# A change to a kernel

A Trainium2 kernel in Tile. Each change is traced through the code before it is run; then its result is given, and at the end why.

## The inputs

From the reference program:

~~~python
D_MODEL = 1024
BATCH = 1
SEQ = 512
DEPTH = 1
MIX_WIDTH = D_MODEL
GMLP_WIDTH = MIX_WIDTH // 2
RWKV_WIDTH = MIX_WIDTH - GMLP_WIDTH
HEAD_DIM = 64
GMLP_HEADS = GMLP_WIDTH // HEAD_DIM
RWKV_HEADS = RWKV_WIDTH // HEAD_DIM
CHUNK = 128
DECAY_LORA = 32
ICLR_LORA = 32
GATE_LORA = 96
RWKV_PROJ = 3 * RWKV_WIDTH + DECAY_LORA + ICLR_LORA + GATE_LORA
IN_WIDTH = 2 * GMLP_WIDTH + RWKV_PROJ
N_GROUPS = 4
EXPERTS_PER_GROUP = 8
N_EXPERTS = N_GROUPS * EXPERTS_PER_GROUP
TOP_K = 2
EXPERT_HIDDEN = 512
MOE_BLOCK = 128
RMS_EPS = 1e-6
LN_EPS = 1e-5
GN_EPS = 64e-5
DEPTH_2 = 2
PLE_DIM = 256
N_EVEN = (DEPTH_2 + 1) // 2
N_ODD = DEPTH_2 // 2
SSD_HEADS = 16
SSD_HEAD_DIM = 64
SSD_INNER = SSD_HEADS * SSD_HEAD_DIM
SSD_GROUPS = 2
SSD_HPG = SSD_HEADS // SSD_GROUPS
SSD_STATE = 128
SSD_CONV = 4
SSD_CHUNK = 128
SSD_XBC = SSD_INNER + 2 * SSD_GROUPS * SSD_STATE
SC_DIM = 1024
SC_CONV = 3
MIX_IN = SSD_INNER + SSD_XBC + SSD_HEADS + 3 * SC_DIM
MIX_OUT = SSD_INNER + SC_DIM
def setup_inputs(seed=0):
    out = dict(first_inputs(seed))
    for name, value in second_inputs(seed + 1).items():
        if name != "x":
            out[name + "_2"] = value
    return out
def setup_inputs(seed=0):
    import zlib
    import numpy as np
    out = dict(_drawn_inputs(seed))
    spreads = {}
    factors = {'ada_b': 4.974,
     'norm1_g': 3.462,
     'gmlp_ln_w': 7.621,
     'gmlp_ln_b': 29.05,
     'gmlp_bs': 3.46,
     'rwkv_w2': 6.962,
     'rwkv_a0': 2.727,
     'rwkv_k_k': 26.138,
     'rwkv_k_a': 5.449,
     'rwkv_gn_w': 27.071,
     'rwkv_gn_b': 46.335,
     'norm2_g': 3.524,
     'router_group_b': 8.0,
     'router_expert_b': 22.628,
     'ssd_conv_b_2': 8.0,
     'ssd_d_2': 4.399,
     'ssd_norm_w_2': 29.595,
     'b_qkv_2': 8.0,
     'attn_sinks_2': 8.0,
     'b_o_2': 5.052,
     'b_ple_gate_2': 8.0}
    for name, (base, spread) in spreads.items():
        noise = np.random.default_rng([zlib.crc32(name.encode()), seed]).standard_normal(out[name].shape)
        drawn = base * np.exp(spread * noise) if base else spread * noise
        out[name] = jnp.asarray(drawn.astype(out[name].dtype))
    for name, factor in factors.items():
        out[name] = (out[name] * factor).astype(out[name].dtype)
    return out
~~~

## The kernel

This version passes the check below. Parts that the changes do not touch are left out, as marked.

~~~python
import math
from contextlib import ExitStack
from itertools import zip_longest
import numpy as np
import concourse.bass as bass
import concourse.tile as tile
from concourse import mybir
F32 = mybir.dt.float32
F32R = mybir.dt.float32r
BF16 = mybir.dt.bfloat16
I32 = mybir.dt.int32
U32 = mybir.dt.uint32
AF = mybir.ActivationFunctionType
OP = mybir.AluOpType
AX = mybir.AxisListType
PSUM = bass.MemoryType.PSUM
T = 512
WT = 1024
D = 1024
DC = D // 128
# ... lines 21 to 38 left out
WIN_GROUPS = [np.arange(_zr + 1536, _zr + 1664), np.arange(_zr + 1568, _zr + 1696)]
for _j in range(4):
    WIN_GROUPS += [np.arange(_zr + o + 128 * _j, _zr + o + 128 * _j + 128) for o in (0, 512, 1024)]
WIN_GROUPS += [np.arange(512 + 256 * _j, 768 + 256 * _j) for _j in range(2)]
WIN_GROUPS += [np.arange(128 * _j, 128 * _j + 128) for _j in range(4)]
# ... lines 44 to 46 left out
def pack_cols(w, groups):
# ... lines 48 to 53 left out
    return np.concatenate(out, axis=1)
CONST = {}
def _const_array(which):
    p = np.arange(128)[:, None]
    q = np.arange(128)[None, :]
    ph, q64 = p % 64, np.arange(64)[None, :]
    row = lambda v: np.broadcast_to(np.asarray(v, np.float32)[None, :], (128, len(v)))
    if which == "c0":
        parts = [("ident", (p == q)), ("ones", np.ones((128, 128))), ("su", (p <= q))]
    elif which == "c1":
        parts = [
            ("bd", (p // 64 == q // 64)),
            ("i64", (ph == q64)),
            ("mu64", (ph < q64)),
            ("mui64", (ph <= q64)),
        ]
        for s in (2, 4, 8, 16, 32):
            parts.append((f"lv{s}", (ph // (2 * s) == q64 // (2 * s)) & (ph % (2 * s) >= s) & (q64 % (2 * s) < s)))
        parts.append(("lv1", ph // 2 == q64 // 2))
        parts.append(("cstart", np.broadcast_to(np.arange(T)[None, :] % 64 != 0, (128, T))))
    elif which == "c2":
# ... lines 75 to 81 stand in the diff
            ("tok", np.arange(4)[None, :] * 128 + p),
        ]
    elif which == "c3":
        j = np.arange(256)[None, :]
        parts = [("band", np.where((j >= p + 1) & (j <= p + 128), 0.0, -1.0e30))]
    n = 0
    for name, a in parts:
        CONST[name] = (which, n, a.shape[1])
        n += a.shape[1]
    return np.concatenate([np.asarray(a, np.float32) for _, a in parts], axis=1)
CONSTS = {n: _const_array(n) for n in ("c0", "c1", "c2", "c3")}
QPERM = np.concatenate([np.arange(64 * h, 64 * h + 64) for c_ in range(2) for i_ in range(4)
                        for h in (8 * c_ + i_, 8 * c_ + 4 + i_)])
def lay_out(inp):
    a = {k: np.asarray(v) for k, v in inp.items()}
    f = {}
    def pv(v):
        return np.asarray(v).reshape(-1, 128).T
    mu = a["rwkv_mu"][0]
    cols = {
# ... lines 102 to 107 left out
        "conv_b": pv(a["ssd_conv_b_2"]), "dskip": pv(np.repeat(a["ssd_d_2"][0], 64)), "ssd_g": pv(a["ssd_norm_w_2"]),
# ... lines 109 to 116 left out
    f["pv"] = np.concatenate([cols[n] for n in PV], axis=1)
# ... lines 118 to 121 left out
    f["wa2"] = np.concatenate([a["rwkv_w2"][0], a["rwkv_a2"][0]], axis=0)
    f["g2"] = a["rwkv_g2"][0]
    f["ln_rows"] = np.concatenate([a["gmlp_ln_w"], a["gmlp_ln_b"]], axis=1)
# ... lines 125 to 127 left out
    f["w_out_a"] = pack_cols(wo[:WOUT_A * 128], [np.arange(m * 128, m * 128 + 128) for m in range(8)])
    f["w_out_b"] = wo[WOUT_A * 128:]
    f["rw"] = np.concatenate([a["router_group_w"][0], a["router_expert_w"][0]], axis=1)
    f["rb"] = np.concatenate([a["router_group_b"], a["router_expert_b"]], axis=1).T
# ... lines 132 to 135 left out
    f["w_mix"] = np.concatenate([wm[:, :2560], wm[:, 2576:]], axis=1)
    f["rows2"] = np.concatenate([a["ssd_dt_bias_2"], a["ssd_a_log_2"], a["attn_sinks_2"], a["b_qkv_2"][:, 1280:]], axis=1)
    f["w_omix"] = a["w_out_mix_2"][0]
    wq = a["w_qkv_2"][0]
    f["w_qkv"] = np.concatenate([wq[:, QPERM], wq[:, 1024:]], axis=1)
# ... lines 141 to 144 left out
    return {k: np.ascontiguousarray(v) for k, v in f.items()}
class Core:
# ... lines 147 to 159 left out
    def c(self, n):
        w, o, m = CONST[n]
        return self.cst[w][:, o:o + m]
# ... lines 163 to 165 left out
    def open_x(self):
        self.xs = ExitStack()
        self.xp = self.xs.enter_context(self.tc.tile_pool(name="xp", bufs=1, side="right", reuse_waits="tile"))
        self.x = self.xp.tile([128, DC, T], F32, name="x")
    def close_x(self):
        self.xs.close()
    def banks(self, **n):
# ... lines 173 to 176 left out
        self.psp = {k: self.psx.enter_context(self.tc.tile_pool(name="ps_" + k, bufs=v, space=PSUM))
                    for k, v in n.items()}
    def weights(self, es, raw, hi, lo):
        self.raw, self.hip, self.lop = ([es.enter_context(self.tc.tile_pool(name=n, bufs=b, reuse_waits="tile"))]
                                        for n, b in (("raw", raw), ("hip", hi), ("lop", lo)))
    def mm(self):
        return self.psp["mm"].tile([128, T], F32, name="mm")
    def aux(self, tag="aux"):
        return self.psp[tag].tile([128, T], F32, name=tag)
# ... lines 186 to 210 left out
    def mm3(self, ps, w, xh, xl, start, stop):
        nc = self.nc
        h, l = w
        nc.tensor.matmul(ps, h, xh, start=start, stop=False)
        nc.tensor.matmul(ps, h, xl, start=False, stop=False)
        nc.tensor.matmul(ps, l, xh, start=False, stop=stop)
    def split(self, src, xh, xl):
        self.nc.scalar.activation(xh, src, AF.Copy)
        self.nc.vector.tensor_tensor(xl, src, xh, op=OP.subtract)
    def linear(self, ws, x, evac, k_outer=False):
        n = ws[0][0].shape[1]
        nm = n // 128
        K = len(ws)
        sl = lambda w, m: (w[0][:, m * 128:(m + 1) * 128], w[1][:, m * 128:(m + 1) * 128])
        if k_outer:
            ps = [self.mm() for _ in range(nm)]
# ... lines 227 to 231 left out
        else:
            for m in range(nm):
                ps = self.mm()
# ... lines 235 to 248 left out
class Weave:
    HOP = 0.15
    def __init__(self):
        self.now, self.done, self.tasks, self.beats, self.free = 0.0, set(), [], [], dict(v=0.0, a=0.0)
    def add(self, name, gen, after=(), pace=None, lead=0.0):
# ... lines 254 to 256 left out
    def then(self, ops):
        at = self.now
        for op in ops.split():
            at = max(at + self.HOP, self.free[op[0]]) + float(op[1:])
            self.free[op[0]] = at
        return at + self.HOP if ops else at
# ... lines 263 to 292 left out
def rms(K, t, xs, out):
    nc, c = K.nc, K.c
    ss = K.aux()
    for k in range(DC):
        sq = t(k % 2)
        nc.scalar.activation(sq, xs[k], AF.Square)
        nc.tensor.matmul(ss, c("ones"), sq, start=(k == 0), stop=(k == DC - 1))
    v = t(2)
    nc.vector.tensor_scalar(v, ss, 1.0 / D, 1e-6, op0=OP.mult, op1=OP.add)
    r = K.rsqrt(v, t(3), t(0))
    for k in range(DC):
        nc.vector.tensor_tensor(out(k), xs[k], r, op=OP.mult)
def modulate(K, xs, gname, mod, sh, sc, out):
    nc = K.nc
    G = K.cp.tile([128, DC], F32, name="nG")
    nc.vector.scalar_tensor_tensor(G, mod[:, sc * 8:sc * 8 + 8], 1.0, K.pv(gname), op0=OP.add, op1=OP.mult)
    for k in range(DC):
# ... lines 310 to 316 left out
def first(K, dbg):
    tc, nc, A = K.tc, K.nc, K.A
    K.banks(mm=2, aux=2, inv=1, ix=1, it=1, seq=1)
# ... lines 320 to 324 left out
    rw = er.enter_context(tc.tile_pool(name="rw", bufs=1))
    rw2 = er.enter_context(tc.tile_pool(name="rw2", bufs=3))
# ... lines 327 to 333 left out
    for h in range(2):
        for i in range(4):
            k = 4 * h + i
            xt = act.tile([128, T], F32, name="xl")
# ... lines 338 to 340 left out
    def ada_rows(c0):
        ps = [K.mm(), K.mm()]
# ... lines 343 to 348 left out
        row = K.wtile(K.lop, F32, "wlo")
        for i in range(2):
            nc.scalar.activation(row[:1, i * 512:(i + 1) * 512], ps[i][:1], AF.Copy)
        pt = K.aux()
        for i in range(8):
            nc.tensor.matmul(pt[:, i:i + 1], row[:1, i * 128:(i + 1) * 128], c("ones")[:1, :1], start=True, stop=True)
        o = c0 // 128
        nc.vector.tensor_tensor(mod[:, o:o + 8], pt[:, :8], pv("ada_b")[:, o:o + 8], op=OP.add)
# ... lines 357 to 365 left out
        ps = K.aux()
# ... lines 367 to 376 left out
    for xn in modulate(K, xin, "norm1_g", mod, 0, 1, lambda k: nt_(k % 2)):
        xh = act.tile([128, T], F32R, name="xh")
        xl = act.tile([128, T], F32R, name="xl")
        K.split(xn, xh, xl)
        h.append((xh, xl))
# ... lines 382 to 412 left out
        nc.scalar.activation(out, ps, AF.Copy, scale=omm[:, col - o:col - o + 1])
# ... lines 414 to 422 left out
    ps = [K.mm(), K.mm()]
# ... lines 424 to 434 left out
    def lin_pair(j):
        for m in range(3):
            ws = take()
            ps = K.mm()
# ... lines 439 to 449 left out
    mb = lambda n, w=8: c(n)[:, None, :].to_broadcast([128, w, 64])
    ST = {}
    def prod(l, r, same=False, bank="aux"):
        ps = K.aux(bank)
# ... lines 454 to 458 left out
        ps = K.aux()
# ... lines 460 to 464 left out
    def rwkv_a(j):
        r, k, v = Z[j, 0], Z[j, 1], Z[j, 2]
        js = slice(j * 128, (j + 1) * 128)
        ps = K.aux()
        nc.tensor.matmul(ps, wa2[:32, js], lx[:32], start=True, stop=True)
        sg = t("sg")
        nc.scalar.activation(sg, ps, AF.Sigmoid, bias=pv("w0", j))
        yield 0.43, "", "a1.85"
        ps = K.aux()
        nc.tensor.matmul(ps, wa2[32:64, js], lx[32:64], start=True, stop=True)
        a = t("a")
        nc.scalar.activation(a, ps, AF.Sigmoid, bias=pv("a0", j))
# ... lines 477 to 484 left out
        nc.vector.tensor_tensor(c8(dm), c8(cs), c8(cs)[:, :, 31:32].to_broadcast([128, 8, 64]), op=OP.subtract)
# ... lines 486 to 488 left out
        ps = K.aux()
# ... lines 490 to 493 left out
        ri = K.rsqrt(sq, t("e1"), bt)
# ... lines 495 to 501 left out
        nc.vector.tensor_tensor(kk, kk, ri, op=OP.mult)
# ... lines 503 to 540 left out
        ps = K.aux()
        nc.tensor.matmul(ps, c("bd"), k2, start=True, stop=True)
        bon = keep("bon")
        nc.vector.tensor_tensor(bon, ps, v, op=OP.mult)
# ... lines 545 to 548 left out
        U, y1 = keep("U"), rw2.tile([128, T], F32, name="q_y1", bufs=4)
        nc.scalar.activation(U, prod(aak, vt), AF.Copy)
        yield 1.28, "", "a0.5"
        nc.scalar.activation(y1, prod(vt, ark), AF.Copy)
        yield 1.28, "", "a0.5"
        ST[j].update(art=art, bon=bon, btt=btt, S=S, arb=arb, U=U, y1=y1, fc=fc)
    def rwkv_inv(j):
# ... lines 556 to 559 left out
        ps = prod(nt, c("i64"), same=True, bank="inv")
# ... lines 561 to 563 left out
        px, pt = K.aux("ix"), K.aux("it")
        for o, i in ((px, X), (pt, XT)):
# ... lines 566 to 571 left out
        for sz in (2, 4, 8, 16, 32):
# ... lines 573 to 580 left out
            grow(pt, P, XT, sz == 32)
            nc.scalar.activation(XT, pt, AF.Copy)
# ... lines 583 to 611 left out
    def rwkv_out(j):
# ... lines 613 to 615 left out
        py = K.aux()
# ... lines 617 to 624 left out
        y = q["y1"]
        nc.vector.tensor_tensor(y, py, y, op=OP.add)
        ps = K.aux()
# ... lines 628 to 632 left out
        ps = K.aux()
        nc.tensor.matmul(ps, c("bd"), sq, start=True, stop=True)
        nc.vector.tensor_scalar(sq, ps, 1.0 / 64, 64e-5, op0=OP.mult, op1=OP.add)
        ri = K.rsqrt(sq, rw.tile([128, T], F32, name="o_ri"))
        yield 0.85, "v0.4 a1.8 v0.6 v0.66 v0.66"
        nc.vector.tensor_tensor(y, y, ri, op=OP.mult)
        nc.vector.tensor_scalar(y, y, pv("gn_w", j), pv("gn_b", j), op0=OP.mult, op1=OP.add)
        nc.vector.tensor_tensor(y, y, q["bon"], op=OP.add)
        ps = K.aux()
        nc.tensor.matmul(ps, g2[:, js], lg, start=True, stop=True)
        nc.vector.tensor_tensor(y, y, ps, op=OP.mult)
    vn = []
    def gmlp_v(q):
        wv = take()
        for b in range(4):
            ps = K.mm()
            bs = slice(b * 128, (b + 1) * 128)
            for k in range(8):
                xh, xl = h[k]
                wh, wl = wv[k]
                nc.tensor.matmul(ps[:, :256], xh[:, bs], wh, start=(k == 0), stop=False)
                nc.tensor.matmul(ps[:, :256], xl[:, bs], wh, start=False, stop=False)
                nc.tensor.matmul(ps[:, :256], xh[:, bs], wl, start=False, stop=(k == 7))
# ... lines 656 to 672 left out
    def gmlp_u():
        lnr = [t("dm"), t("e1")]
        r_ = A["ln_rows"]
        for i in range(2):
            nc.gpsimd.dma_start(lnr[i], bass.AP(tensor=r_.tensor, offset=r_.offset + i * 512, ap=[[0, 128], [1, 512]]))
# ... lines 678 to 681 left out
        for i in range(2):
            w3 = wsT[i].rearrange("p (h t) -> p h t", t=128)
            nc.gpsimd.dma_start(w3, A["gmlp_wsT"][:, 4 * i:4 * i + 4, :])
            nc.vector.tensor_tensor(w3, w3, c("su")[:, None, :].to_broadcast([128, 4, 128]), op=OP.mult)
        bst = t("kt")
        bs_ = A["gmlp_bs"]
        for s in range(2):
            nc.gpsimd.dma_start(bst[s * 64:(s + 1) * 64].rearrange("p (j t) -> p j t", t=128),
                                bass.AP(tensor=bs_.tensor, offset=bs_.offset + s * 128,
                                        ap=[[0, 64], [256, 4], [1, 128]]))
        for m in range(4):
            ws = take()
            ps = K.mm()
# ... lines 695 to 707 left out
            nc.vector.tensor_tensor(g.rearrange("p (b t) -> p b t", b=4), pm.rearrange("p (b t) -> p b t", b=4),
                                    bst[:, None, m * 128:(m + 1) * 128].to_broadcast([128, 4, 128]), op=OP.add)
# ... lines 710 to 714 left out
    def fin(i, y):
        xh = act.tile([128, T], F32R, name="xh")
        xl = act.tile([128, T], F32R, name="xl")
        K.split(y, xh, xl)
        yT[i] = (xh, xl)
    def add_x(m, ps):
        nc.vector.scalar_tensor_tensor(K.x[:, m, :], ps, mod[:, 16 + m:17 + m], K.x[:, m, :], op0=OP.mult, op1=OP.add)
    def out_a():
        for m in range(8):
            ws = take()
            ps = K.mm()
# ... lines 726 to 731 left out
        after = [DENSE[i - 1] for i in [DENSE.index(n)] if i] + dict(L2=["A0"], L3=["A1"], u=["A3"]).get(n, [])
# ... lines 733 to 744 left out
    for k in range(DC):
        nc.sync.dma_start(K.x[:, k, :], A["xT"][128 * k:128 * k + 128, :])
    w.run("O1")
    fin(4, ST[0]["y1"])
    fin(5, ST[1]["y1"])
# ... lines 750 to 752 left out
    fin(6, ST[2]["y1"])
    fin(7, ST[3]["y1"])
    wb = [take()[0], take()[0]]
    K.banks(mm=4, aux=4)
    K.ss = K.aux()
# ... lines 758 to 762 left out
    for m in range(8):
        ps = K.mm()
        ms = slice(m * 128, m * 128 + 128)
        for i in range(2):
            K.mm3(ps, (wb[i][0][:, ms], wb[i][1][:, ms]), *yT[6 + i], start=(i == 0), stop=(i == 1))
        add_x(m, ps)
        if m > 1:
            square()
        sqs.append(rw.tile([128, T], F32, name="o_sq" if m % 2 else "o_ri"))
        nc.scalar.activation(sqs[-1], K.x[:, m, :], AF.Square)
    square()
    square()
    K.mod = mod
    er.close()
    if dbg:
        dbg(K, locals())
    es.close()
DENSE = ["L0", "L1", "L2", "v0", "L3", "v1", "u"]
LEAD = dict(A=2.0, I=0.0, Q=6.0, O=0.0)
# ... lines 782 to 787 stand in the diff
    ET = mybir.EngineType
    K.mid = K.ctx.enter_context(tc.tile_pool(name="mid", bufs=1))
    es = ExitStack()
    K.weights(es, 6, 7, 7)
# ... lines 792 to 798 stand in the diff
    yd = tc.dram_tile([2 * T, D], F32, name="yd")
    rwt = mo.tile([128, DC, 36], F32, name="rwt")
    nc.gpsimd.dma_start(rwt, A["rw"].rearrange("(k p) n -> p k n", p=128))
    rbt = mo.tile([128, 1], F32, name="rbt")
    nc.gpsimd.dma_start(rbt[:36], A["rb"])
    one16, bef16 = mo.tile([128, 128], BF16, name="one16"), mo.tile([128, 128], BF16, name="bef16")
    nc.scalar.activation(one16, c("ones"), AF.Copy)
    nc.scalar.activation(bef16, c("before"), AF.Copy)
    gate0 = A["moe_gate"][0].rearrange("(p k) n -> p k n", p=128)
    def weights(name, e):
        src = A["moe_" + name][e]
        if len(src.shape) == 3:
            src = src.rearrange("o k n -> (o k) n")
        src = src.rearrange("(p k) n -> p k n", p=128)
        kt = WT // src.shape[2]
        hs = []
        for k in range(0, src.shape[1], kt):
            hs += K.prep(src[:, k:k + kt, :], kt, src.shape[2])
# ... lines 817 to 820 left out
    h2 = rt.tile([128, DC, T], F32, name="h2")
    ps_l = K.mm()
    v = rt.tile([128, T], F32, name="n0")
    nc.vector.tensor_scalar(v, K.ss, 1.0 / D, 1e-6, op0=OP.mult, op1=OP.add)
    r = K.rsqrt(v, rt.tile([128, T], F32, name="n1"), rt.tile([128, T], F32, name="n2"))
    G = mo.tile([128, DC], F32, name="nG")
    nc.vector.scalar_tensor_tensor(G, mod[:, 32:40], 1.0, pv("norm2_g"), op0=OP.add, op1=OP.mult)
    for k in range(DC):
# ... lines 829 to 831 left out
        nc.tensor.matmul(ps_l[:36], rwt[:, k, :], hk, start=(k == 0), stop=(k == DC - 1))
    LT = rt.tile([36, T], F32, name="LT")
    nc.scalar.activation(LT, ps_l[:36], AF.Identity, bias=rbt[:36])
    ps_l = K.mm()
    for b in range(4):
        nc.tensor.transpose(ps_l[:, b * 36:(b + 1) * 36], LT[:, b * 128:(b + 1) * 128], c("ident")[:36, :36])
    L = rt.tile([128, 4, 36], F32, name="L")
    nc.vector.tensor_copy(L.rearrange("p b n -> p (b n)"), ps_l[:, :144])
    for b in range(4):
        ht = rt.tile([128, D], F32, name="ht", bufs=2)
        for q in range(2):
            ps = K.aux()
            for i in range(4):
                nc.tensor.transpose(ps[:, i * 128:(i + 1) * 128], h2[:, 4 * q + i, b * 128:(b + 1) * 128], c("ident"))
# ... lines 846 to 851 left out
    V = nc.vector
    io = lambda name, m: c(name)[:, None, :].to_broadcast([128, 4, m])
    bc = lambda a, m: a[:, :, None].to_broadcast([128, 4, m])
    def first_max(x, m, iob):
        mx, eq, mn, oh = sm([4]), sm([4, m]), sm([4]), sm([4, m])
        V.tensor_reduce(mx, x, axis=AX.X, op=OP.max)
        V.tensor_tensor(eq, x, bc(mx, m), op=OP.is_equal)
        V.tensor_tensor(eq, eq, io(iob, m), op=OP.mult)
        V.tensor_reduce(mn, eq, axis=AX.X, op=OP.min)
        V.tensor_tensor(oh, io(iob, m), bc(mn, m), op=OP.is_equal)
# ... lines 862 to 865 left out
    ge, gs, gp = sm([4, 4]), sm([4]), sm([4])
    V.tensor_tensor(ge, gl, bc(gm, 4), op=OP.subtract)
    nc.scalar.activation(ge, ge, AF.Exp)
    V.tensor_reduce(gs, ge, axis=AX.X, op=OP.add)
    V.reciprocal(gp, gs)
    pr, sel = sm([4, 4, 8]), sm([4, 8])
    V.tensor_tensor(pr, el, og[:, :, :, None].to_broadcast([128, 4, 4, 8]), op=OP.mult)
# ... lines 873 to 878 left out
    V.tensor_tensor(e2, m2, m1, op=OP.subtract)
    nc.scalar.activation(e2, e2, AF.Exp)
    V.tensor_scalar(den, e2, 1.0, None, op0=OP.add)
# ... lines 882 to 886 left out
    for i, o in enumerate((o1, o2)):
        V.tensor_tensor(E[i].rearrange("p b (g e) -> p b g e", g=4), og[:, :, :, None].to_broadcast([128, 4, 4, 8]),
                        o[:, :, None, :].to_broadcast([128, 4, 4, 8]), op=OP.mult)
    Es = sm([4, 32], BF16)
    V.tensor_tensor(Es, E[0], E[1], op=OP.add)
# ... lines 892 to 895 left out
    for b in range(4):
        nc.tensor.matmul(rk3[:, b + 1:5, :], one16, Es[:, b:b + 1, :].to_broadcast([128, 4 - b, 32]), start=False,
                         stop=(b == 3), skip_group_check=True)
    ps_c = ps_r[:, 128:160]
    cnt, st, zero32 = sm([32], p=mo), sm([32], p=mo), sm([32])
    V.tensor_copy(cnt, ps_c)
    V.tensor_scalar(zero32, cnt, 0.0, None, op0=OP.mult)
    V.tensor_tensor_scan(st, cnt, zero32, 0.0, op0=OP.add, op1=OP.add)
    V.tensor_tensor(st, st, cnt, op=OP.subtract)
    sti = sm([32], I32, p=mo)
    V.tensor_copy(sti, st)
    rks, tmp, pos = sm([4, 32]), sm([2, 4, 32]), sm([2, 4])
    both = lambda x: x[:, None, :, :].to_broadcast([128, 2, 4, 32])
    V.tensor_tensor(rks, rk3[:, :4, :], st[:, None, :].to_broadcast([128, 4, 32]), op=OP.add)
    V.tensor_tensor(tmp, E2, both(rks), op=OP.mult)
    V.tensor_reduce(pos, tmp, axis=AX.X, op=OP.add)
    posi, pm, pb = sm([2, 4], I32), sm([2, 4], I32), sm([2, 4], I32)
    V.tensor_copy(posi, pos)
    V.tensor_scalar(pm, posi, 127, None, op0=OP.bitwise_and)
    V.tensor_scalar(pb, posi, 7, None, op0=OP.arith_shift_right)
    pmf, pbf = sm([2, 4]), sm([2, 4])
    V.tensor_copy(pmf, pm)
    V.tensor_copy(pbf, pb)
# ... lines 919 to 925 stand in the diff
            V.tensor_scalar(R, c("io128"), pmf[:, i, b:b + 1], None, op0=OP.is_equal)
            nc.tensor.matmul(ps_t[:, :8], R, B[:, b, :], start=(i == 0 and b == 0), stop=(i == 1 and b == 3))
    tki = sm([8], I32)
    V.tensor_copy(tki, ps_t[:, :8])
    rank = sm([2, 4], p=mo)
    V.tensor_tensor(tmp, E2, both(rk3[:, :4, :]), op=OP.mult)
    V.tensor_reduce(rank, tmp, axis=AX.X, op=OP.add)
    yrow = sm([2, 4], p=mo)
    V.tensor_scalar(yrow[:, 0, :], c("tok"), 1.0, None, op0=OP.add)
    V.tensor_scalar(yrow[:, 1, :], c("tok"), float(T + 1), None, op0=OP.add)
    wtk = sm([2, 4], p=mo)
    V.tensor_copy(wtk, wt)
    ps_y = K.aux()
# ... lines 939 to 951 stand in the diff
        V.tensor_copy(w, ps[:, m:2 * m])
        return yi, w
    yi, ws = rows_of(ps_y, 32, lambda _, sh, dt=F32: sm(sh, dt, p=mo))
# ... lines 955 to 961 stand in the diff
                                     in_offset=bass.IndirectOffsetOnAxis(ap=tki[:, s:s + 1], axis=0))
        xv = xg.rearrange("p (f k) -> p k f", k=8)
        for q in range(2):
            ps = K.aux()
            for i in range(4):
                nc.tensor.transpose(ps[:, i * 128:(i + 1) * 128], xv[:, 4 * q + i, :], c("ident"))
# ... lines 968 to 974 stand in the diff
        p = rt.tile([128, 2, T], F32, name="p")
        nc.sync.dma_start(p, A["pT"][i].rearrange("(k p) t -> p k t", p=128))
        ph, pl = rt.tile([128, 2, T], F32R, name="ph"), rt.tile([128, 2, T], F32R, name="pl")
        K.split(p, ph, pl)
        wp = [K.prep(A["w_ple"][i][k * 128:(k + 1) * 128, None, :], 1, D)[0] for k in range(2)]
        for m in range(8):
            ms = slice(m * 128, m * 128 + 128)
            ps = K.mm()
            for k in range(2):
                K.mm3(ps, (wp[k][0][:, ms], wp[k][1][:, ms]), ph[:, k, :], pl[:, k, :], start=(k == 0), stop=(k == 1))
            o = rt.tile([128, T], F32, name="po", bufs=2)
# ... lines 986 to 994 stand in the diff
    V.tensor_copy(nxi, qe[:, 31:32])
    E32 = [sm([4, 32], p=mo) for _ in range(2)]
    for i in range(2):
        nc.gpsimd.tensor_copy(E32[i], E[i])
    E = E32
    er.close()
    wk = pool(name="wk", bufs=2)
    def lin(ps, xh, xl, ww, n0=0):
        for k in range(len(ww)):
            wh, wl = ww[k]
            wh, wl = wh[:, n0:n0 + 512], wl[:, n0:n0 + 512]
            nc.tensor.matmul(ps, xh[:, k, :], wh, start=(k == 0), stop=False)
            nc.tensor.matmul(ps, xl[:, k, :], wh, start=False, stop=False)
            nc.tensor.matmul(ps, xh[:, k, :], wl, start=False, stop=(k == len(ww) - 1))
    def gated(e, start, wg=None):
# ... lines 1010 to 1021 stand in the diff
        return g
    def turned(g):
# ... lines 1024 to 1039 stand in the diff
                                     in_=y, in_offset=None, bounds_check=2 * T - 1, oob_is_err=False)
    def overflow(total):
# ... lines 1042 to 1072 stand in the diff
        V.tensor_tensor(qt, qt, blk, op=OP.add)
        V.tensor_scalar(blk, blk, 0.5, None, op0=OP.is_gt)
        V.tensor_tensor(qt, qt, blk, op=OP.mult)
        V.tensor_scalar(qt, qt, -1.0, None, op0=OP.add)
# ... lines 1077 to 1088 stand in the diff
                               skip_runtime_bounds_check_because=why)
# ... lines 1090 to 1095 stand in the diff
            down(e, *turned(gated(e, start)), y1, w1)
        eo.close()
    hid = None
    for e in range(32):
        start = None
        if e:
            start = nc.values_load(sti[0:1, e:e + 1], engines=(ET.Activation, ET.DVE), min_val=0, max_val=SLOTS,
                                   skip_runtime_bounds_check_because="the starts are sums of the experts' counts")
        g = gated(e, start, None if e else wg0)
        if e:
# ... lines 1106 to 1113 stand in the diff
    ys = []
    for b in range(4):
        for i in range(2):
            o = (2 * b + i) * D
            ys.append(rooms[:, o:o + D])
            nc.sync.dma_start(ys[-1], yd[i * T + b * 128:i * T + (b + 1) * 128, :])
    ss = K.mm()
    K.r = K.xp.tile([128, T], F32, name="r3")
    for b in range(4):
        y0, y1 = ys[2 * b:2 * b + 2]
        bs = slice(b * 128, (b + 1) * 128)
        V.tensor_tensor(y0, y0, y1, op=OP.add)
        for q in range(2):
            ps = K.aux()
            for i in range(4):
                nc.tensor.transpose(ps[:, i * 128:(i + 1) * 128], y0[:, (4 * q + i) * 128:(4 * q + i + 1) * 128],
                                    c("ident"))
            for i in range(4):
# ... lines 1132 to 1134 left out
            sq = wk.tile([128, 4, 128], F32, name="eg")
# ... lines 1136 to 1138 left out
        v = wk.tile([128, 128], F32, name="cv")
        V.tensor_scalar(v, ss[:, bs], 1.0 / D, 1e-6, op0=OP.mult, op1=OP.add)
# ... lines 1141 to 1143 left out
class LayerNorm:
    def __init__(self, K, t):
        self.K, self.t = K, t
        self.s, self.q = t("s"), t("q")
        self.n = [0, 0]
    def add(self, x, half=None):
# ... lines 1150 to 1162 left out
    def finish(self, half):
        K, nc = self.K, self.K.nc
# ... lines 1165 to 1169 left out
        nc.scalar.activation(m, p1[:, sl], AF.Copy, scale=1.0 / D)
        sq = self.t("sq")[:, sl]
        nc.scalar.activation(sq, p1[:, sl], AF.Square, scale=1.0 / D)
        nc.vector.scalar_tensor_tensor(v, p2[:, sl], 1.0 / D, sq, op0=OP.mult, op1=OP.subtract)
        nc.vector.tensor_scalar(v, v, 0.0, 1e-5, op0=OP.max, op1=OP.add)
        self.m, self.r = m, K.rsqrt(v, self.t("r")[:, sl], sq)
    def apply(self, x, half, g, b, xh, xl):
        nc = self.K.nc
        sl = HALVES[half]
        x, xh, xl = x[:, sl], xh[:, sl], xl[:, sl]
# ... lines 1180 to 1182 left out
        self.K.split(x, xh, xl)
def second(K, out, dbg=None):
    tc, nc, A = K.tc, K.nc, K.A
    c, pv, V = K.c, K.pv, nc.vector
# ... lines 1187 to 1190 left out
    nc.gpsimd.dma_start(rows, bass.AP(tensor=r_.tensor, offset=r_.offset, ap=[[0, 128], [1, 304]]))
    dtb, alog, snk, bv = rows[:, 0:16], rows[:, 16:32], rows[:, 32:48], rows[:, 48:304]
    chunks = lambda: [K.x[:, k, :] for k in range(DC)]
    act = es.enter_context(tc.tile_pool(name="act", bufs=16, reuse_waits="tile"))
    pair = lambda: (act.tile([128, T], F32R, name="xh"), act.tile([128, T], F32R, name="xl"))
# ... lines 1196 to 1199 left out
    for k in range(DC):
        V.scalar_tensor_tensor(xs_[k], xs_[k], pv("final_g", k), K.r, op0=OP.mult, op1=OP.mult)
        xh, xl = pair()
        K.split(xs_[k], xh, xl)
        x3.append((xh, xl))
    xd = tc.dram_tile([D, T], F32, name="xd")
    for k in range(DC):
# ... lines 1207 to 1210 left out
    sp = eb.enter_context(tc.tile_pool(name="ssd", bufs=1, reuse_waits="tile"))
# ... lines 1212 to 1239 left out
    K.split(wdr, wdh, wdl)
    ps = K.mm()
    for k in range(DC):
        ks = slice(k * 16, k * 16 + 16)
        K.mm3(ps[:16], (wdh[:, ks], wdl[:, ks]), *x3[k], start=(k == 0), stop=(k == DC - 1))
    dtT = t1("ar")
    nc.scalar.activation(dtT[:16], ps[:16], AF.Copy)
    ps = K.mm()
    for b in range(4):
        nc.tensor.transpose(ps[:, b * 16:(b + 1) * 16], dtT[:16, b * 128:(b + 1) * 128], c("ident")[:16, :16])
    u = sp.tile([128, 4, 16], F32, name="d_u")
    V.tensor_tensor(u, ps[:, :64].rearrange("p (b h) -> p b h", b=4), dtb[:, None, :].to_broadcast([128, 4, 16]), op=OP.add)
# ... lines 1252 to 1256 left out
    V.tensor_scalar(z, y, 2.0, None, op0=OP.add)
    V.reciprocal(z, z)
    V.tensor_tensor(z, z, y, op=OP.mult)
    V.tensor_tensor(w, z, z, op=OP.mult)
    V.tensor_scalar(y, w, 1.0 / 17, 1.0 / 15, op0=OP.mult, op1=OP.add)
    for i in range(13, 0, -2):
        V.tensor_tensor(y, y, w, op=OP.mult)
        V.tensor_scalar(y, y, 1.0 / i, None, op0=OP.add)
    V.tensor_tensor(y, y, z, op=OP.mult)
    V.tensor_scalar(u, u, 0.0, None, op0=OP.max)
    dt = sm("dt")
    V.scalar_tensor_tensor(dt, y, 2.0, u, op0=OP.mult, op1=OP.add)
# ... lines 1269 to 1271 left out
    V.scalar_tensor_tensor(da, dt, -1.0, na[:, None, :].to_broadcast([128, 4, 16]), op0=OP.mult, op1=OP.mult)
    ps = K.aux()
# ... lines 1274 to 1276 left out
    ps = K.aux()
# ... lines 1278 to 1282 left out
    V.tensor_tensor(dtd, dtd, dt, op=OP.mult)
    ps = K.aux()
# ... lines 1285 to 1292 left out
    def short(i0):
        wb, wc, wh = (group(2560 + o + i0 * 128) for o in (0, 1024, 2048))
        for i in range(2):
# ... lines 1296 to 1309 left out
            xh, xl = pair()
            K.split(o, xh, xl)
            ysc.append((xh, xl))
    state = {}
    def ssd(b, g):
# ... lines 1315 to 1317 left out
        for i in range(4):
            nc.tensor.transpose(px[:, i * 128:(i + 1) * 128], xf[4 * g + i][:, bs], c("ident"))
# ... lines 1320 to 1322 left out
        V.tensor_tensor(h3(xdt), p3, dt[:, b, hs, None].to_broadcast([128, 8, 64]), op=OP.mult)
        ps = K.aux()
# ... lines 1325 to 1327 left out
        row = sp.tile([128, 8, 128], F32, name="s2_row")
        nc.scalar.dma_start(row, bass.AP(tensor=ard.tensor, offset=ard.offset + (b * 16 + g * 8) * 128,
                                         ap=[[0, 128], [128, 8], [1, 128]]))
        M = sp.tile([128, 8, 128], F32, name="s2_M")
        for h in range(8):
            V.tensor_scalar(M[:, h, :], row[:, h, :], acs[:, b, g * 8 + h:g * 8 + h + 1], 0.0,
                            op0=OP.subtract, op1=OP.min)
        nc.scalar.activation(M, M, AF.Exp)
        V.tensor_tensor(M, M, cb[:, None, :].to_broadcast([128, 8, 128]), op=OP.mult)
        if b:
            nc.scalar.activation(row, row, AF.Exp)
            V.tensor_tensor(row, row, Cf[g][:, None, bs].to_broadcast([128, 8, 128]), op=OP.mult)
        py = K.aux()
        for h in range(8):
            o = py[(h % 2) * 64:(h % 2) * 64 + 64, (h // 2) * 128:(h // 2 + 1) * 128]
            nc.tensor.matmul(o, xdt[:, h * 64:(h + 1) * 64], M[:, h, :], start=True, stop=(b == 0))
            if b:
                nc.tensor.matmul(o, state[g][:, h * 64:(h + 1) * 64], row[:, h, :], start=False, stop=True)
        if b < 3:
            xde = t1("xde")
            V.tensor_tensor(h3(xde), p3, dtd[:, b, hs, None].to_broadcast([128, 8, 64]), op=OP.mult)
            ps = K.aux()
            nc.tensor.transpose(ps[:, :128], Bf[g][:, bs], c("ident"))
# ... lines 1351 to 1357 left out
            else:
                V.tensor_tensor(h3(state[g]), h3(state[g]), dec[:, b, hs, None].to_broadcast([128, 8, 64]), op=OP.mult)
# ... lines 1360 to 1369 left out
    for g in range(2):
# ... lines 1371 to 1386 left out
        ps = K.aux()
# ... lines 1388 to 1391 left out
        for m in range(4 * g, 4 * g + 4):
            V.scalar_tensor_tensor(xf[m], xf[m], pv("ssd_g", m), r, op0=OP.mult, op1=OP.mult)
            ysd[m] = pair()
            K.split(xf[m], *ysd[m])
    eb.close()
    K.open_x()
    for k in range(DC):
        nc.scalar.dma_start(K.x[:, k, :], xd[k * 128:(k + 1) * 128, :])
    lp = es.enter_context(tc.tile_pool(name="lp", bufs=1, reuse_waits="tile"))
    lp2 = es.enter_context(tc.tile_pool(name="lp2", bufs=2, reuse_waits="tile"))
    lt = lambda n: lp.tile([128, T], F32, name="l_" + n)
# ... lines 1403 to 1409 left out
        x, ps = K.x[:, m, sl], ps[:, sl]
# ... lines 1411 to 1419 left out
    def residual_norm(wss, ys, m0, ln, g, b, i, scale=ALPHA, bias=None):
        ws = [cols(w, j) for w in wss for j in range(2)]
        xs = [pair() for _ in range(DC)]
        for half, hs in enumerate(HALVES):
            for j, w in enumerate(ws):
                ps = K.mm()
# ... lines 1426 to 1429 left out
            for k in range(DC):
                ln.apply(K.x[:, k, :], half, pv(g, i * 8 + k), pv(b, i * 8 + k), *xs[k])
        return xs
    def linear_halves(ws, xs):
        ps = [K.mm() for _ in ws]
        for hs in HALVES:
            for k in range(DC):
                for p, w in zip(ps, ws):
                    K.mm3(p[:, hs], w[k], xs[k][0][:, hs], xs[k][1][:, hs], start=(k == 0), stop=(k == DC - 1))
        return ps
    def ffn_ple(i, xs, last):
        wg, wu, wd = A["w_ffn_gate"][i], A["w_ffn_up"][i], A["w_ffn_down"][i]
        ln = LayerNorm(K, lt)
        for p0, pn in ((0, 8), (8, 8), (16, 6)):
            hid = []
            for m in range(p0, p0 + pn, 2):
# ... lines 1446 to 1449 left out
                def fin(j):
# ... lines 1451 to 1454 left out
                    K.split(h, *hid[-1])
# ... lines 1456 to 1473 left out
        def ev(m, ps):
# ... lines 1475 to 1483 left out
            else:
                new.append(pair())
                K.split(x, *new[-1])
        for m, ps in enumerate(linear_halves([cols(w, j) for w in (gate(0), gate(1)) for j in range(2)], xs)):
# ... lines 1488 to 1491 left out
    ln = LayerNorm(K, lt)
# ... lines 1493 to 1498 left out
    ap = eq.enter_context(tc.tile_pool(name="at", bufs=1, reuse_waits="tile"))
    ap2 = eq.enter_context(tc.tile_pool(name="at2", bufs=2, reuse_waits="tile"))
    K.const("c3", ap)
    K.banks(mm=2, sc=2, pt=2, po=2)
    q = ap.tile([128, DC, T], F32, name="q")
# ... lines 1504 to 1508 left out
    for b in range(4):
        ps = K.mm()
        bs = slice(b * 128, (b + 1) * 128)
        for k in range(DC):
            xh, xl = xs[k]
            wh, wl = wv[k]
            nc.tensor.matmul(ps[:, :256], xh[:, bs], wh, start=(k == 0), stop=False)
            nc.tensor.matmul(ps[:, :256], xh[:, bs], wl, start=False, stop=False)
            nc.tensor.matmul(ps[:, :256], xl[:, bs], wh, start=False, stop=(k == DC - 1))
        V.tensor_tensor(vv[:, b, :], ps[:, :256], bv, op=OP.add)
    band = c("band")
    def attend(kc, b):
# ... lines 1521 to 1525 left out
        for s in range(2):
            hs = slice(s * 64, s * 64 + 64)
            for i0 in (0, 2):
# ... lines 1529 to 1539 left out
                nm, es_, sm_ = (ap2.tile([128, 2], F32, name=n_) for n_ in ("pn", "pe", "ps"))
# ... lines 1541 to 1550 left out
                pt = K.aux("pt")
                for i in range(2):
                    for kb in range(nb):
                        o = (i * 2 + kb) * 128
                        nc.tensor.transpose(pt[:, o:o + 128], P[:, i, kb * 128:(kb + 1) * 128], c("ident"))
                PT = lt2("h")
                if nb == 2:
                    nc.scalar.activation(PT, pt, AF.Copy)
                else:
                    v2 = lambda t: t.rearrange("p (i k q) -> p i k q", i=2, k=2)[:, :, 0, :]
                    nc.scalar.activation(v2(PT), v2(pt), AF.Copy)
# ... lines 1562 to 1574 left out
    def attended(kc):
        for b in range(4):
            attend(kc, b)
        for m in range(4 * kc, 4 * kc + 4):
            os_.append(pair())
            K.split(q[:, m, :], *os_[-1])
# ... lines 1581 to 1586 left out
    K.banks(mm=4, aux=4)
    ln = LayerNorm(K, lt)
# ... lines 1589 to 1594 left out
def model(tc, A, out):
    with ExitStack() as ctx:
        K = Core(tc, ctx, A)
        first(K, None)
        moe(K, None)
        second(K, out)
def kernel(**inputs):
# ... lines 1602 to 1608 left out
    out = nc.dram_tensor("out_0_dram", (D, T), F32, kind="ExternalOutput").ap()
# ... lines 1610 to 1612 left out
    return np.ascontiguousarray(np.asarray(r.results[0]["out_0_dram"]).T)[None]
~~~

## The check

Each version is built for the chip and then run in the instruction-level simulator with its race detector on. The run must end, and the outputs must be finite and agree with the reference within bounds. A version can fail by a data race, a semaphore race, a deadlock, NaN or inf, wrong values, a read of memory that it has not written, or a refusal by the build. The simulator fills memory that was never written with NaN and refuses most reads of bytes that still belong to an earlier tile. Tile gives a tile its slot at its first write; tiles of one tag take their slots in the order in which the code first writes them, while other ready work may be reordered; a deadlock over slots is found when the kernel is built.

## Change 1, to the kernel above

~~~diff
--- before.py
+++ after.py
@@ -75,7 +75,7 @@
         parts = [
             ("before", (p < q)),
             ("io128", row(np.arange(128))),
-            ("io8", row(np.arange(8))),
+            ("io16", row(np.arange(16))),
             ("io32", row(np.arange(32))),
             ("io4b", row(np.arange(4) - 4)),
             ("io8b", row(np.arange(8) - 8)),
@@ -782,6 +782,8 @@
 PACE = dict(L0=0.64, L1=2.0, L2=1.6, v0=2.0, L3=2.0, v1=1.6, u=1.4, out=0.8)
 BIG = 1.0e6
 SLOTS = 2 * T
+BLK = 96
+MORE = 10
 def moe(K, dbg):
     tc, nc, A = K.tc, K.nc, K.A
     c, pv, mod = K.c, K.pv, K.mod
@@ -792,7 +794,7 @@
     pool = lambda **k: es.enter_context(tc.tile_pool(reuse_waits="tile", **k))
     mo = pool(name="mo", bufs=1)
     mo2 = pool(name="mo2", bufs=2)
-    xsort = mo.tile([128, DC, SLOTS + 128], F32, name="xsort")
+    xsort = mo.tile([128, DC, SLOTS + BLK], F32, name="xsort")
     K.const("c2", mo)
     wg0 = []
     h2d = tc.dram_tile([T, D], F32, name="h2d")
@@ -919,7 +921,7 @@
     ps_t = K.aux()
     for i in range(2):
         B = sm([4, 8])
-        V.tensor_tensor(B, io("io8", 8), bc(pbf[:, i, :], 8), op=OP.is_equal)
+        V.tensor_tensor(B, c("io16")[:, None, :8].to_broadcast([128, 4, 8]), bc(pbf[:, i, :], 8), op=OP.is_equal)
         V.tensor_tensor(B, B, bc(c("tok"), 8), op=OP.mult)
         for b in range(4):
             R = rt.tile([128, 128], F32, name="R", bufs=3)
@@ -939,13 +941,14 @@
     for i in range(2):
         for b in range(4):
             R = rt.tile([128, 128], F32, name="R", bufs=3)
-            V.tensor_scalar(R, c("io128"), rank[:, i, b:b + 1], None, op0=OP.is_equal)
+            V.tensor_scalar(R[:, :BLK], c("io128")[:, :BLK], rank[:, i, b:b + 1], None, op0=OP.is_equal)
             B = rt.tile([128, 64], F32, name="B2", bufs=3)
             V.tensor_scalar(B[:, :32], E[i][:, b, :], yrow[:, i, b:b + 1], None, op0=OP.mult)
             V.tensor_scalar(B[:, 32:], E[i][:, b, :], wt[:, i, b:b + 1], None, op0=OP.mult)
-            nc.tensor.matmul(ps_y[:, :64], R, B, start=(i == 0 and b == 0), stop=(i == 1 and b == 3))
+            nc.tensor.matmul(ps_y[:BLK, :64], R[:, :BLK], B, start=(i == 0 and b == 0), stop=(i == 1 and b == 3))
     def rows_of(ps, m, mk):
         f, yi, w = mk("f", [m]), mk("yi", [m], I32), mk("w", [m])
+        f, yi, w, ps = f[:BLK], yi[:BLK], w[:BLK], ps[:BLK]
         V.tensor_scalar(f, ps[:, :m], 0.5, BIG, op0=OP.is_lt, op1=OP.mult)
         V.tensor_tensor(f, f, ps[:, :m], op=OP.add)
         V.tensor_scalar(yi, f, -1.0, None, op0=OP.add)
@@ -955,7 +958,7 @@
     for r in raw0:
         wg0 += K.conv(*r)
     V.memset(xsort[:, :, SLOTS:], 0.0)
-    x0 = [mo.tile([128, DC, 128], F32R, name=n_) for n_ in ("x0h", "x0l")]
+    x0 = [mo.tile([128, DC, BLK], F32R, name=n_) for n_ in ("x0h", "x0l")]
     for s in range(8):
         xg = h2.rearrange("p k t -> p (k t)")[:, s % 4 * D:s % 4 * D + D]
         nc.gpsimd.indirect_dma_start(out=xg, out_offset=None, in_=h2d,
@@ -968,7 +971,7 @@
             o = xsort[:, 4 * q:4 * q + 4, s * 128:(s + 1) * 128]
             ps = ps.rearrange("p (k t) -> p k t", k=4)
             if s == 0:
-                K.split(ps, x0[0][:, 4 * q:4 * q + 4, :], x0[1][:, 4 * q:4 * q + 4, :])
+                K.split(ps[:, :, :BLK], x0[0][:, 4 * q:4 * q + 4, :], x0[1][:, 4 * q:4 * q + 4, :])
             (nc.scalar.copy if q else V.tensor_copy)(o, ps)
     K.ple = tc.dram_tile([2, D, T], F32, name="ple")
     for i in range(2):
@@ -986,9 +989,9 @@
             nc.scalar.activation(o, ps, AF.Copy)
             nc.sync.dma_start(K.ple[i, ms, :], o)
     nx, qe, qs = sm([32], p=mo), sm([32], p=mo), sm([32], p=mo)
-    V.tensor_scalar(nx, cnt, 128.5, None, op0=OP.is_gt)
-    for lim in (256.5, 384.5):
-        V.scalar_tensor_tensor(nx, cnt, lim, nx, op0=OP.is_gt, op1=OP.add)
+    V.tensor_scalar(nx, cnt, BLK + 0.5, None, op0=OP.is_gt)
+    for lim in range(2 * BLK, T, BLK):
+        V.scalar_tensor_tensor(nx, cnt, lim + 0.5, nx, op0=OP.is_gt, op1=OP.add)
     V.tensor_tensor_scan(qe, nx, zero32, 0.0, op0=OP.add, op1=OP.add)
     V.tensor_tensor(qs, qe, nx, op=OP.subtract)
     nxi = sm([1], I32, p=mo)
@@ -1010,12 +1013,12 @@
         if start is None:
             xh, xl = x0
         else:
-            xh = wk.tile([128, DC, 128], F32R, name="exh")
-            xl = wk.tile([128, DC, 128], F32R, name="exl")
-            K.split(xsort[:, :, bass.ds(start, 128)], xh, xl)
-        pg, pu = K.mm(), K.mm()
+            xh = wk.tile([128, DC, BLK], F32R, name="exh")
+            xl = wk.tile([128, DC, BLK], F32R, name="exl")
+            K.split(xsort[:, :, bass.ds(start, BLK)], xh, xl)
+        pg, pu = K.mm()[:BLK], K.mm()[:BLK]
         lin(pg, xh, xl, wg or weights("gate", e))
-        g = wk.tile([128, 512], F32, name="eg")
+        g = wk.tile([BLK, 512], F32, name="eg")
         nc.scalar.activation(g, pg, AF.Silu)
         lin(pu, xh, xl, weights("up", e))
         V.tensor_tensor(g, g, pu, op=OP.mult)
@@ -1024,16 +1027,16 @@
         gv = g.rearrange("p (f k) -> p k f", k=4)
         pt = K.aux()
         for k in range(4):
-            nc.tensor.transpose(pt[:, k * 128:(k + 1) * 128], gv[:, k, :], c("ident"))
-        hh = wk.tile([128, 4, 128], F32R, name="ehh")
-        hl = wk.tile([128, 4, 128], F32R, name="ehl")
-        K.split(pt.rearrange("p (k t) -> p k t", k=4), hh, hl)
+            nc.tensor.transpose(pt[:, k * BLK:(k + 1) * BLK], gv[:, k, :], c("ident")[:BLK, :BLK])
+        hh = wk.tile([128, 4, BLK], F32R, name="ehh")
+        hl = wk.tile([128, 4, BLK], F32R, name="ehl")
+        K.split(pt[:, :4 * BLK].rearrange("p (k t) -> p k t", k=4), hh, hl)
         return hh, hl
     def down(e, hh, hl, yi, w):
         wd = weights("down", e)
-        y = wk.tile([128, D], F32, name="ey")
+        y = wk.tile([BLK, D], F32, name="ey")
         for q in range(2):
-            pd = K.aux()
+            pd = K.aux()[:BLK]
             lin(pd, hh, hl, wd, q * 512)
             nc.scalar.activation(y[:, q * 512:(q + 1) * 512], pd, AF.Copy, scale=w)
         nc.gpsimd.indirect_dma_start(out=yd, out_offset=bass.IndirectOffsetOnAxis(ap=yi, axis=0),
@@ -1042,31 +1045,29 @@
         eo = ExitStack()
         ov = eo.enter_context(tc.tile_pool(name="ov", bufs=1))
         om = lambda n, shape, dt=F32: ov.tile([128] + shape, dt, name="o_" + n)
-        ge, lt_, t8 = om("ge", [8, 32]), om("lt", [8, 32]), om("t8", [8, 32])
-        q3 = c("io8")[:, :, None].to_broadcast([128, 8, 32])
-        b3 = lambda t: t[:, None, :].to_broadcast([128, 8, 32])
+        ge, lt_, t8 = om("ge", [16, 32]), om("lt", [16, 32]), om("t8", [16, 32])
+        q3 = c("io16")[:, :, None].to_broadcast([128, 16, 32])
+        b3 = lambda t: t[:, None, :].to_broadcast([128, 16, 32])
         V.tensor_tensor(ge, q3, b3(qe), op=OP.is_ge)
-        eqf, stf = om("eqf", [8]), om("stf", [8])
+        eqf, stf = om("eqf", [16]), om("stf", [16])
         V.tensor_reduce(eqf, ge, axis=AX.X, op=OP.add)
         V.tensor_scalar(eqf, eqf, 31.0, None, op0=OP.min)
         V.tensor_tensor(lt_, q3, b3(qs), op=OP.is_ge)
         V.tensor_tensor(ge, lt_, ge, op=OP.subtract)
         V.tensor_tensor(t8, q3, b3(qs), op=OP.subtract)
-        V.tensor_scalar(t8, t8, 1.0, 128.0, op0=OP.add, op1=OP.mult)
+        V.tensor_scalar(t8, t8, 1.0, float(BLK), op0=OP.add, op1=OP.mult)
         V.tensor_tensor(t8, t8, b3(st), op=OP.add)
         V.tensor_tensor(t8, t8, ge, op=OP.mult)
         V.tensor_reduce(stf, t8, axis=AX.X, op=OP.add)
-        eqi, sqi = om("eqi", [8], I32), om("sqi", [8], I32)
+        eqi, sqi = om("eqi", [16], I32), om("sqi", [16], I32)
         V.tensor_copy(eqi, eqf)
         V.tensor_copy(sqi, stf)
         qt, pl_ = om("qt", [2, 4]), om("pl", [2, 4])
-        ri, rj = om("ri", [2, 4], I32), om("rj", [2, 4], I32)
-        V.tensor_copy(ri, rank)
-        V.tensor_scalar(rj, ri, 127, None, op0=OP.bitwise_and)
-        V.tensor_copy(pl_, rj)
-        V.tensor_scalar(rj, ri, 7, None, op0=OP.arith_shift_right)
         blk, tmp = om("blk", [2, 4]), om("tmp", [4, 32])
-        V.tensor_copy(blk, rj)
+        V.tensor_scalar(blk, rank, BLK - 0.5, None, op0=OP.is_gt)
+        for lim in range(2 * BLK, T, BLK):
+            V.scalar_tensor_tensor(blk, rank, lim - 0.5, blk, op0=OP.is_gt, op1=OP.add)
+        V.scalar_tensor_tensor(pl_, blk, -float(BLK), rank, op0=OP.mult, op1=OP.add)
         for i in range(2):
             V.tensor_tensor(tmp, E[i], qs[:, None, :].to_broadcast([128, 4, 32]), op=OP.mult)
             V.tensor_reduce(qt[:, i, :], tmp, axis=AX.X, op=OP.add)
@@ -1077,12 +1078,12 @@
         ps = K.aux()
         for i in range(2):
             for b in range(4):
-                R, B = om("R", [128]), om("B", [16])
-                V.tensor_scalar(R, c("io128"), pl_[:, i, b:b + 1], None, op0=OP.is_equal)
-                V.tensor_scalar(B[:, :8], c("io8"), qt[:, i, b:b + 1], yrow[:, i, b:b + 1], op0=OP.is_equal, op1=OP.mult)
-                V.tensor_scalar(B[:, 8:], c("io8"), qt[:, i, b:b + 1], wtk[:, i, b:b + 1], op0=OP.is_equal, op1=OP.mult)
-                nc.tensor.matmul(ps[:, :16], R, B, start=(i == 0 and b == 0), stop=(i == 1 and b == 3))
-        yq, wq = rows_of(ps, 8, om)
+                R, B = om("R", [BLK]), om("B", [32])
+                V.tensor_scalar(R, c("io128")[:, :BLK], pl_[:, i, b:b + 1], None, op0=OP.is_equal)
+                V.tensor_scalar(B[:, :16], c("io16"), qt[:, i, b:b + 1], yrow[:, i, b:b + 1], op0=OP.is_equal, op1=OP.mult)
+                V.tensor_scalar(B[:, 16:], c("io16"), qt[:, i, b:b + 1], wtk[:, i, b:b + 1], op0=OP.is_equal, op1=OP.mult)
+                nc.tensor.matmul(ps[:BLK, :32], R, B, start=(i == 0 and b == 0), stop=(i == 1 and b == 3))
+        yq, wq = rows_of(ps, 16, om)
         with tc.For_i(0, total, 1) as q:
             why = "blocks and experts are counted on the chip"
             e = nc.values_load(eqi[0:1, bass.ds(q, 1)], engines=(ET.SP,), min_val=0, max_val=31,
@@ -1090,6 +1091,7 @@
             start = nc.values_load(sqi[0:1, bass.ds(q, 1)], engines=(ET.Activation, ET.DVE), min_val=0, max_val=SLOTS,
                                    skip_runtime_bounds_check_because=why)
             y1, w1 = om("y1", [1], I32), om("w1", [1])
+            y1, w1 = y1[:BLK], w1[:BLK]
             V.tensor_copy(y1, yq[:, bass.ds(q, 1)])
             V.tensor_copy(w1, wq[:, bass.ds(q, 1)])
             e = bass.ds(e, 1)
@@ -1106,8 +1108,8 @@
             down(e - 1, *hid, yi[:, e - 1:e], ws[:, e - 1:e])
         hid = turned(g)
     down(31, *hid, yi[:, 31:], ws[:, 31:])
-    total = nc.values_load(nxi[0:1, 0:1], min_val=0, max_val=7,
-                           skip_runtime_bounds_check_because="at most 7 blocks of 128 lie beyond the experts' first")
+    total = nc.values_load(nxi[0:1, 0:1], min_val=0, max_val=MORE,
+                           skip_runtime_bounds_check_because="no more blocks lie beyond the experts' first")
     with tc.If(total > 0):
         overflow(total)
     rooms = xsort.rearrange("p k s -> p (k s)")
~~~

### Trace

1. The diff in order.
 - c2: `io8` becomes `io16`, 8 columns wider.
 - `BLK = 96`, `MORE = 10`.
 - `xsort` goes from 1152 to 1120 slots.
 - `B` for `tki` reads `io16[:, None, :8]`.
 - `R`, `ps_y` and the rows from `rows_of` shrink to 96 partitions or columns.
 - `x0h`/`x0l` and the `K.split` feeding them go to 96 tokens.
 - `nx` uses limits in steps of 96.
 - `gated`, `turned`, `down`: `exh`, `exl`, `eg`, `ehh`, `ehl`, `ey` and the `mm`/`aux` views go to 96.
 - `overflow`: tables of 16 blocks, block number and place by comparisons, `R` [96], `B` [32], `ps[:96, :32]`, `y1`/`w1` cut to 96.
 - `total` has max 10.

2. Constant. `row(np.arange(16))` gives [128,16], and `CONST` offsets come from `a.shape[1]`, so `io32`, `io4b`, `io8b` and `tok` all shift together. Is a printed `io8` read left? The three printed uses (`B`, `q3`, the `B` columns in `overflow`) are all renamed; `io8b` is another name. Old and new `B` for `tki` are both compared against the values 0..7, since `io16[:, None, :8]` is [128,1,8] broadcast to [128,4,8]. Closed.

3. Does `xsort` cover every read? `gated` reads `bass.ds(start, 96)` with `max_val=SLOTS`, ending at 1024+96 = 1120, exactly the width. The memset writes `SLOTS:`, 96 columns; the eight `s` trips write 0..1023 in both halves of k. Every column is written before any expert's read. In `rooms`, a row has 8*1120 = 8960 elements and the last slice ends at 7*1024+1024 = 8192. Closed.

4. Dispatch table. `R[:, :BLK]` is written and `R[:, :BLK]` is read as the stationary operand, K=128, M=96; the output is `ps_y[:96, :64]`. `rows_of` then narrows `f, yi, w, ps` to 96, so no read reaches partitions 96..127 of `ps_y`, which this group leaves unwritten. For expert e and row p<96, the sum is the token row plus 1 if some token has rank p, else 0. Zero gives BIG, minus 1 is 999999, beyond `bounds_check=2 * T - 1`, and `oob_is_err=False` drops it. Ranks of 96 and more match no column and must come from `overflow`. The returned `yi` and `w` are the narrowed views, so `yi[:, e - 1:e]` is [96,1], matching `y` [96,1024] and `pd` [96,512].

5. The `s == 0` split: `ps` is [128,4,128] after the rearrange, `ps[:, :, :96]` is [128,4,96], and each x0 slice is [128,4,96]. ScalarE reads PSUM into `x0h`; VectorE subtracts with one PSUM input and one SBUF input, within the Trainium skill's limit of one PSUM tensor input (PSUM). Expert 0 starts at slot 0, and slots 0..95 are in `s == 0`. Closed.

6. Count of extra blocks. `range(192, 512, 96)` is 192, 288, 384, 480. With 96.5 first, cnt 96 gives 0, 97 gives 1, 192 gives 1, 193 gives 2, 480 gives 4, 481 gives 5, 512 gives 5. ceil(512/96)-1 is 5, and no expert has more than 512 tokens, since `E[0]` and `E[1]` choose different experts for a token. Is 10 a true maximum? Each of k extra blocks needs 96 filled rows before it, and each expert having one needs at least one further row: 96k+1 <= 1024 gives k <= 10. Eleven would need 1056. Reaching 10 is possible (two experts of 481), and 16 table columns cover it. The old bound was floor(1023/128) = 7, so the passing constant follows the same formula.

7. Expert body shapes. `K.mm()[:96]` is [96,512]; `lin` has stationary `xh[:, k, :]` [128,96] and moving [128,512], output [96,512], one bank. Is a partial quadrant group a concern? 96 is three whole quadrants, and the group starts with `start` at k 0, so bits clear over quadrants 0..2, the same ones written. `g` is [96,512], all written by Silu and multiplied by `pu` [96,512]. PSUM and SBUF operands all start at partition 0, so VectorE inputs never start in different quadrants.

8. `turned`. `gv[:, k, :]` is [96,128] with stride 4; its transpose is [128,96] with the [96,96] corner of `ident`. Outputs are columns 0..95, 96..191, 192..287, 288..383; 384 fp32 is 1536 bytes, inside one 2 KiB bank. The split reads `pt[:, :384]`, all written, as [128,4,96]. Row f*4+k of g's columns lands at partition f, slice k, as before, and the down weights keep that layout. `lin(pd, hh, hl, wd, q*512)` gives [96,512]; `y` receives both halves before the scatter. The scatter reads 96 written rows.

9. Does sharing the tag `eg` break? It is first [96,512], later `[128, 4, 128]`, both 2048 bytes per partition; slots are sized to the largest, and fewer partitions still reserve all 128. The later `sq` stands after the experts. No trouble.

10. Overflow tables, worked by hand. Let cnt[3]=200, cnt[7]=100, others small. nx[3]=2, nx[7]=1; qe is 2 from expert 3 to 6 and 3 from 7; qs[3]=0, qs[7]=2.
 - q=0: experts 0,1,2 have qe=0, so eqf=3; start (0-0+1)*96+st[3] = st[3]+96.
 - q=1: eqf=3, start st[3]+192.
 - q=2: qe<=2 for experts 0..6, eqf=7, start st[7]+96.
 - q=15: eqf=32 clipped to 31, `ge` difference 0, start 0, never reached by the loop.
 Largest real start is below st+cnt <= 1024, so it fits max_val.

11. Rank to block. Rank 95: 95 > 95.5 false, blk 0. Rank 96: blk 1, place 96-96=0. Rank 191: 191 > 191.5 false, blk 1, place 95. Rank 192: blk 2, place 0. Rank 511: thresholds 95.5, 191.5, 287.5, 383.5, 479.5 all exceeded, blk 5, place 31. Is the removed `ri`/`rj` path needed elsewhere? `pl_` now comes from `blk` and `rank` in fp32, exact for these integers; `blk` is written before `qt` reads it. Then qt=(qs+blk)*[blk>0.5]-1: blk 0 gives -1, matching no column; rank 192 of expert 3 gives 1, agreeing with step 10.

12. Overflow gather. `B[:, :16]` and `B[:, 16:]` fill all 32 columns; `R` is fully written at 96; the output is `ps[:96, :32]`. `rows_of(ps, 16, om)` reads columns 0..15 and 16..31 of 96 partitions. Both pointer scalars are fp32. In the loop q reaches at most 9, inside 16. `y1[:BLK]`, `w1[:BLK]` and `yq[:, bass.ds(q, 1)]` are all [96,1]; no read of the unwritten 32 partitions occurs.

13. Is `yd` complete for the final load? Every (token, choice) has rank < 96 and is in the first block, or has exactly one overflow (qt, place). So every one of 1024 rows is written once, given `total` blocks run; distinct rows mean the scatters do not overlap.

14. Space. `xsort` loses 1 KiB and x0 2 KiB; two slots of each of exh and exl lose 4 KiB, and of ehh and ehl 2 KiB. `ge`, `lt`, `t8` gain 3 KiB in `ov`, with small tables beside them. The peak falls. No wait is hand-written; Tile orders the new instructions, and the replaced integer ops leave no reader.

15. Weighing. No fault stands. The riskiest access is the dynamic `xsort[:, :, bass.ds(start, BLK)]` at start 1024, closed by `V.memset(xsort[:, :, SLOTS:], 0.0)` over exactly 96 slots; next is the block bound, closed by 96k+1 <= 1024. What remains is whether unprinted lines hold a stale width or a use of `io8`. The forecast is a pass.

Verdict before the run: it passes the check (chance of passing: 91 in 100).

### Result

The version passed the check.

## Why change 1 passed

A near version was refused by the build:

~~~text
AssertionError: matmul output partition dimension mismatch: expected 128 (lhsT free dimension), but got 96
  line 1601, in model: moe(K, None)
  line 1106, in moe: g = gated(e, start, None if e else wg0)
  line 1020, in gated: lin(pg, xh, xl, wg or weights("gate", e))
  line 1009, in lin: nc.tensor.matmul(ps, xh[:, k, :], wh, start=(k == 0), stop=False)
~~~

From that version to this one:

~~~diff
--- before.py
+++ after.py
@@ -959,5 +959,5 @@
         wg0 += K.conv(*r)
     V.memset(xsort[:, :, SLOTS:], 0.0)
-    x0 = [mo.tile([128, DC, 128], F32R, name=n_) for n_ in ("x0h", "x0l")]
+    x0 = [mo.tile([128, DC, BLK], F32R, name=n_) for n_ in ("x0h", "x0l")]
     for s in range(8):
         xg = h2.rearrange("p k t -> p (k t)")[:, s % 4 * D:s % 4 * D + D]
@@ -972,5 +972,5 @@
             ps = ps.rearrange("p (k t) -> p k t", k=4)
             if s == 0:
-                K.split(ps, x0[0][:, 4 * q:4 * q + 4, :], x0[1][:, 4 * q:4 * q + 4, :])
+                K.split(ps[:, :, :BLK], x0[0][:, 4 * q:4 * q + 4, :], x0[1][:, 4 * q:4 * q + 4, :])
             (nc.scalar.copy if q else V.tensor_copy)(o, ps)
     K.ple = tc.dram_tile([2, D, T], F32, name="ple")
~~~

The block width had to change for expert 0 too. It does not take its rows through `bass.ds(start, BLK)` but from `xh, xl = x0`, tiles filled much earlier in the `s == 0` trip. `gated` now cuts the output with `pg, pu = K.mm()[:BLK], K.mm()[:BLK]`, so the stationary operand must have 96 columns.

The near version still made `x0` as `[128, DC, 128]` and split the whole `ps` into it. Its `xh[:, k, :]` had 128 columns against a 96-partition output. The message says exactly that, "expected 128 (lhsT free dimension), but got 96", and its traceback goes through `None if e else wg0` to the first matmul of `lin`. The lines that differ are `x0 = [mo.tile([128, DC, BLK], ...` and `K.split(ps[:, :, :BLK], ...`. They make both sides 96 and keep the split's shapes equal. The rule, that output partitions equal the free size of `lhsT`, comes from the message.

The other experts get 96 from `exh` and `exl`. Rows of rank 96 and above go to `overflow`, where `MORE = 10` covers every extra block: 96·10 + 1 = 961 fits in 1024 rows, and 96·11 + 1 = 1057 does not.

On a chip. No chip run of this version is shown, and a pass in the simulator leaves that open.

The trace in hindsight. The forecast was right. Step 5 checked the `x0` shapes and step 7 the 96-column stationary operand; together they close the point where the near version failed, though step 7 did not say that expert 0's operand is `x0`. One slip: step 6, "Eleven would need 1056"; by its own formula it is 96·11 + 1 = 1057, and the bound of 10 stands. Step 6's "choose different experts for a token" rests on left-out lines. The pass settles the doubt in step 15 about a stale width or `io8` in unprinted lines, as far as the build and this run go. Whether the test's counts entered `overflow`, or came near 10 blocks, no run shown tells.

To carry over. When a block width shrinks, check the path that the first trip takes through tiles prepared ahead of the loop: the stationary operand's free size must equal the matmul output's partition count there too.
